# A change to a kernel

A Trainium2 kernel in Tile. Each change is traced through the code before it is run; then its result is given, and at the end why.

## The inputs

From the reference program:

~~~python
D_MODEL = 1024
BATCH = 1
SEQ = 1024
DEPTH = 1
EXPAND = 2
D_MIX = EXPAND * D_MODEL
RET_WIDTH = D_MIX // 2
MLA_WIDTH = D_MIX - RET_WIDTH
RET_V_DIM = 128
RET_QK_DIM = 64
RET_HEADS = RET_WIDTH // RET_V_DIM
MLA_V = 128
MLA_NOPE = 64
MLA_ROPE = 32
MLA_HEADS = MLA_WIDTH // MLA_V
Q_LORA = 384
KV_LORA = 256
CHUNK = 128
Q_BLOCK = 128
ROPE_BASE = 10000.0
EPS = 1e-6
SPLIT_SIZES = (
    RET_HEADS * RET_QK_DIM,
    RET_HEADS * RET_QK_DIM,
    RET_WIDTH,
    RET_WIDTH,
    Q_LORA,
    KV_LORA,
    MLA_ROPE,
    MLA_WIDTH,
)
D_IN = sum(SPLIT_SIZES)
kernel_name = "hybrid_retention_mla_block"
_drawn_inputs = setup_inputs
def setup_inputs(seed: int = 0) -> dict:
    key = jax.random.key(seed)
    ks = jax.random.split(key, 24)
    f32 = jnp.float32
    def nrm(k, shape, scale):
        return jax.random.normal(k, shape, f32) * scale
    def gain(k, shape):
        return 1.0 + 0.02 * jax.random.normal(k, shape, f32)
    x = jax.random.normal(ks[0], (BATCH, SEQ, D_MODEL), f32)
    c = jax.random.normal(ks[1], (BATCH, D_MODEL), f32)
    offsets = jax.random.randint(ks[2], (BATCH, 1), 0, 4096, dtype=jnp.int32)
    positions = jnp.arange(SEQ, dtype=jnp.int32)[None, :] + offsets
    heads = np.arange(RET_HEADS, dtype=np.float32)
    base_logit = jnp.asarray(np.log(2.0 ** (5.0 + heads) - 1.0), f32)
    return {
        "x": x,
        "c": c,
        "positions": positions,
        "norm_w": gain(ks[3], (D_MODEL,)),
        "w_ada": nrm(ks[4], (D_MODEL, 3 * D_MODEL), 0.2 * D_MODEL ** -0.5),
        "b_ada": nrm(ks[5], (3 * D_MODEL,), 0.02),
        "w_in": nrm(ks[6], (D_MODEL, D_IN), D_MODEL ** -0.5),
        "ret_decay_logit_fwd": base_logit + 0.1 * jax.random.normal(ks[7], (RET_HEADS,), f32),
        "ret_decay_logit_bwd": base_logit + 0.1 * jax.random.normal(ks[8], (RET_HEADS,), f32),
        "ret_gn_w": gain(ks[9], (RET_HEADS, RET_V_DIM)),
        "q_norm_w": gain(ks[10], (Q_LORA,)),
        "w_uq": nrm(ks[11], (Q_LORA, MLA_HEADS * (MLA_NOPE + MLA_ROPE)), Q_LORA ** -0.5),
        "kv_norm_w": gain(ks[12], (KV_LORA,)),
        "w_ukv": nrm(ks[13], (KV_LORA, MLA_HEADS * (MLA_NOPE + MLA_V)), KV_LORA ** -0.5),
        "qn_nope_w": gain(ks[14], (MLA_NOPE,)),
        "qn_rope_w": gain(ks[15], (MLA_ROPE,)),
        "kn_nope_w": gain(ks[16], (MLA_NOPE,)),
        "kn_rope_w": gain(ks[17], (MLA_ROPE,)),
        "mla_out_norm_w": gain(ks[18], (MLA_WIDTH,)),
        "w_out": nrm(ks[19], (D_MIX, D_MODEL), D_MIX ** -0.5),
    }
def setup_inputs(seed=0):
    import zlib
    import numpy as np
    out = dict(_drawn_inputs(seed))
    spreads = {}
    factors = {'norm_w': 8.0,
     'b_ada': 3.923,
     'ret_gn_w': 8.0,
     'q_norm_w': 8.0,
     'kv_norm_w': 8.0,
     'qn_nope_w': 8.0,
     'qn_rope_w': 8.0,
     'kn_nope_w': 8.0,
     'kn_rope_w': 8.0,
     'mla_out_norm_w': 8.0}
    for name, (base, spread) in spreads.items():
        noise = np.random.default_rng([zlib.crc32(name.encode()), seed]).standard_normal(out[name].shape)
        drawn = base * np.exp(spread * noise) if base else spread * noise
        out[name] = __import__('jax').numpy.asarray(drawn.astype(out[name].dtype))
    for name, factor in factors.items():
        out[name] = (out[name] * factor).astype(out[name].dtype)
    return out
~~~

## The kernel

This version passes the check below. Parts that the changes do not touch are left out, as marked.

~~~python
from contextlib import ExitStack
import numpy as np
import concourse.bass as bass
import concourse.tile as tile
from concourse import mybir
from concourse.masks import make_identity
F32 = mybir.dt.float32
F32R = mybir.dt.float32r
I32 = mybir.dt.int32
AF = mybir.ActivationFunctionType
ALU = mybir.AluOpType
AX = mybir.AxisListType
PSUM = bass.MemoryType.PSUM
DRAM = bass.MemoryType.DRAM
P = 128
D = 1024
S = 1024
KT = D // P
NT = S // P
H = 8
QL = 384
KL = 256
EPS = 1e-6
MAGIC = 12582912.0
def body(tc, I, O):
    nc = tc.nc
    V, A, G, T, SY = nc.vector, nc.scalar, nc.gpsimd, nc.tensor, nc.sync
    top = ExitStack()
    const = top.enter_context(tc.tile_pool(name="const", bufs=1))
    dram = top.enter_context(tc.tile_pool(name="dram", bufs=1, space=DRAM))
    def ctile(name, cols, dt=F32):
        return const.tile([P, cols], dt, name=name, tag=name)
    sm_in = ctile("small", SMALL_N)
    SY.dma_start(out=sm_in, in_=I["small"])
    pos_i = ctile("pos", NT, I32)
    A.dma_start(out=pos_i, in_=I["pos"])
    (c_sb, nw, bada, lgt, gnw, qnw, kvnw, qk96, rw, monw, rowc, invf, rel) = (
        sm_in[:, o:o + n] for o, n in SMALL.values())
    rel = rel.rearrange("p (a b) -> p a b", a=3)
    ident = ctile("ident", P)
    make_identity(nc, ident)
    ones = ctile("ones", 1)
    V.memset(ones, 1.0)
    neghalf = ctile("neghalf", 24)
    V.memset(neghalf, -0.5)
    epst = ctile("epst", 24)
    V.memset(epst, EPS)
    def rstd(out, ms, n):
        e = const.tile([P, 24], F32, name="rs_e", tag="rs_e", bufs=3)
        G.tensor_tensor(out=e[:, :n], in0=ms, in1=epst[:, :n], op=ALU.add)
        G.tensor_tensor(out=out, in0=e[:, :n], in1=neghalf[:, :n], op=ALU.pow)
    def mm3(out, lh, ll, rh, rl, first, last, **kw):
        T.matmul(out, lh, rh, start=first, stop=False, **kw)
        T.matmul(out, lh, rl, start=False, stop=False, **kw)
        T.matmul(out, ll, rh, start=False, stop=last, **kw)
    p_lat = None
    s_h = ExitStack()
    s_ring = ExitStack()
    p_h = s_h.enter_context(tc.tile_pool(name="ph", bufs=1, side="left", reuse_waits="tile"))
    p_ring = s_ring.enter_context(tc.tile_pool(name="ring", bufs=7, side="right", reuse_waits="tile"))
    def split(raw, shape, tag_h="wh", tag_l="wl", pool=None, eng=G):
        pool = pool or p_ring
        n = raw.shape[1]
        hi = pool.tile([P, n], F32R, name=tag_h, tag=tag_h)
        lo = pool.tile([P, n], F32R, name=tag_l, tag=tag_l)
        A.copy(out=hi, in_=raw)
        eng.tensor_tensor(out=lo, in0=raw, in1=hi, op=ALU.subtract)
        return hi.rearrange(*shape[0], **shape[1]), lo.rearrange(*shape[0], **shape[1])
    def wpage(src, n, k, pool=None, tag="wr", bufs=2):
        raw = (pool or p_ring).tile([P, n], F32, name="wr", tag=tag, bufs=bufs)
        SY.dma_start(out=raw, in_=src)
        return split(raw, (("p (k n) -> p k n",), {"k": k}))
    ps1 = ExitStack()
    pp = ps1.enter_context(tc.tile_pool(name="ps1", bufs=1, space=PSUM, reuse_waits="tile"))
    def acc(n=512):
        return pp.tile([P, n], F32, name="acc", tag="acc", bufs=NACC)
    def sm(n=512):
        return pp.tile([P, n], F32, name="sm", tag="sm", bufs=8 - NACC)
    hh = [p_h.tile([P, S], F32R, name=f"hh{k}", tag=f"hh{k}") for k in range(KT)]
    hl = [p_h.tile([P, S], F32R, name=f"hl{k}", tag=f"hl{k}") for k in range(KT)]
    modg = ctile("modg", KT)
    s_w = [None] * KT
    ts_ = lambda t: slice(t * P, (t + 1) * P)
    rts = ExitStack()
    p_rc = rts.enter_context(tc.tile_pool(name="rc", bufs=1, side="left", reuse_waits="tile"))
    st = ExitStack()
    p_st = st.enter_context(tc.tile_pool(name="start", bufs=1, side="left", reuse_waits="tile"))
    sc_col = ctile("sc_col", KT)
    A.activation(sc_col, c_sb, AF.Silu)
    sc = p_ring.tile([P, D], F32, name="sc", tag="wh")
    def bcast_row(dst, r):
        for half in range(2):
            ps = sm()
            for q in range(4):
                t = half * 4 + q
                T.matmul(ps[:, ts_(q)], r[:, t:t + 1].broadcast_to([P, P]), ident, start=True, stop=True)
            A.copy(out=dst[:, half * 512:(half + 1) * 512], in_=ps)
    bcast_row(sc, sc_col)
    xn = p_st.tile([P, KT, S], F32, name="xn", tag="xn")
    r_x = ctile("r_x", NT)
    msq = ctile("msq", NT)
    def wa_tile(f, pool, tag, bufs):
        wa = pool.tile([P, D], F32, name="wa", tag=tag, bufs=bufs)
        SY.dma_start(out=wa, in_=I["w_ada"][f])
        return wa
    ld = {}
    def load(*what):
        for kind, n in what:
            src = {"s": I["w_ada"][KT + n], "b": I["w_ada"][n], "x": I["x"][ts_(n)], "w": I["w_ret"][0][n % 4]}[kind]
            if kind == "w":
                t_ = p_ring.tile([P, D], F32, name="wr", tag="wr", bufs=2)
            elif kind == "x" and n in WLX:
                t_ = p_ring.tile([P, D], F32, name="xl", tag="wl")
            else:
                t_ = p_st.tile([P, D], F32, name="x", tag="xw", bufs=XW)
            SY.dma_start(out=t_, in_=src)
            ld[kind, n] = t_
    def x_tile(t, bank):
# ... lines 119 to 125 left out
        V.tensor_scalar(out=msq[:, t:t + 1], in0=msq[:, t:t + 1], scalar1=1.0 / D, scalar2=EPS, op0=ALU.mult, op1=ALU.add)
        G.tensor_tensor(out=r_x[:, t:t + 1], in0=msq[:, t:t + 1], in1=neghalf[:, 0:1], op=ALU.pow)
        V.tensor_scalar(out=x_, in0=x_, scalar1=r_x[:, t:t + 1], scalar2=None, op0=ALU.mult)
        for z in range(2):
            ps = bank()
            for q in range(4):
                T.transpose(ps[:, ts_(q)], x_[:, ts_(4 * z + q)], ident)
            dst, src = xn[:, 4 * z:4 * z + 4, ts_(t)], ps.rearrange("p (a b) -> p a b", a=4)
            if z == 0:
# ... lines 135 to 139 left out
    V.scalar_tensor_tensor(out=c1, in0=bada[:, KT:2 * KT], scalar=1.0, in1=nw, op0=ALU.add, op1=ALU.mult)
    def modulation(k):
        mp = p_st.tile([P, 2], F32, name="mp", tag="mp", bufs=3)
        for i, kind in enumerate("sb"):
            wa = ld[kind, k]
            V.scalar_tensor_tensor(out=wa, in0=wa, scalar=1.0, in1=sc, op0=ALU.mult, op1=ALU.mult,
                                   accum_out=mp[:, i:i + 1])
        b1 = p_st.tile([P, 2], F32, name="b1", tag="b1", bufs=3)
        V.scalar_tensor_tensor(out=b1[:, 0:1], in0=mp[:, 0:1], scalar=nw[:, k:k + 1], in1=c1[:, k:k + 1],
                               op0=ALU.mult, op1=ALU.add)
        V.tensor_tensor(out=b1[:, 1:2], in0=mp[:, 1:2], in1=bada[:, k:k + 1], op=ALU.add)
        b1s[k] = b1
    def features(k, half):
        sl = slice(half * 512, half * 512 + 512)
        A.activation(xn[:, k, sl], xn[:, k, sl], AF.Identity, bias=b1s[k][:, 1:2], scale=b1s[k][:, 0:1])
        i0 = A.copy(out=hh[k][:, sl], in_=xn[:, k, sl])
        V.tensor_tensor(out=hl[k][:, sl], in0=xn[:, k, sl], in1=hh[k][:, sl], op=ALU.subtract)
        return i0
    w0, acc0 = [], []
    def w_page(j):
        w0.append(split(ld["w", j], (("p (k n) -> p k n",), {"k": 2}), eng=V))
    def products(k, lo, hi):
        wh, wl = w0[k // 2]
        for t in range(lo, hi):
            mm3(acc0[t], hh[k][:, ts_(t)], hl[k][:, ts_(t)], wh[:, k % 2], wl[:, k % 2], k == 0, k == KT - 1)
    rtmp = p_ring.tile([P, 4, NT, 32], F32, name="rtmp", tag="wh")
    load(*(("x", t) for t in range(4)), ("s", 0), ("b", 0), ("w", 0), *(("x", t) for t in range(4, 8)))
# ... lines 167 to 174 left out
    for t in range(4, 8):
        x_tile(t, sm)
    acc0 += [sm() for _ in range(4)]
    for k in range(KT):
        if k:
            modulation(k)
        if k % 2 == 0 and k + 2 < KT:
            load(("w", k // 2 + 1))
        if 3 <= k + 2 < KT:
            load(("s", k + 2), ("b", k + 2))
        if k and k % 2 == 0:
            w_page(k // 2)
        for half in range(2):
# ... lines 188 to 194 left out
    V.scalar_tensor_tensor(out=lt[0], in0=lgt, scalar=-1.0, in1=lgt, op0=ALU.mult, op1=ALU.max)
    A.activation(lt[1], lt[0], AF.Exp, scale=-1.0)
    V.tensor_scalar(out=lt[2], in0=lt[1], scalar1=2.0, scalar2=None, op0=ALU.add)
    V.reciprocal(out=lt[2], in_=lt[2])
    V.tensor_tensor(out=lt[1], in0=lt[1], in1=lt[2], op=ALU.mult)
    V.tensor_tensor(out=lt[2], in0=lt[1], in1=lt[1], op=ALU.mult)
    V.memset(lt[3], 1.0 / 17.0)
    for m in (15, 13, 11, 9, 7, 5, 3, 1):
        V.tensor_tensor(out=lt[3], in0=lt[3], in1=lt[2], op=ALU.mult)
        V.tensor_scalar(out=lt[3], in0=lt[3], scalar1=1.0 / m, scalar2=None, op0=ALU.add)
    V.tensor_tensor(out=lt[3], in0=lt[3], in1=lt[1], op=ALU.mult)
    V.tensor_scalar(out=lt[4], in0=lgt, scalar1=0.0, scalar2=None, op0=ALU.min)
    V.scalar_tensor_tensor(out=lg, in0=lt[3], scalar=-2.0, in1=lt[4], op0=ALU.mult, op1=ALU.add)
    lgs = ctile("lgs", H)
    V.tensor_copy(out=lgs[0:64], in_=lg[0:64, 0:8])
    V.tensor_copy(out=lgs[64:128], in_=lg[64:128, 8:16])
    gch = ctile("gch", H)
    A.activation(gch, lgs, AF.Exp, scale=128.0)
    kfac = const.tile([P, H, 2], F32, name="kfac", tag="kfac")
    A.activation(kfac[:, :, 0], lg[:, 0:8], AF.Exp, scale=rowc[:, 0:1])
    A.activation(kfac[:, :, 1], lg[:, 8:16], AF.Exp, scale=rowc[:, 1:2])
    V.tensor_scalar(out=kfac, in0=kfac, scalar1=0.125, scalar2=None, op0=ALU.mult)
    qfac = p_rc.tile([P, H, P], F32, name="qfac", tag="qfac")
    mask = p_rc.tile([P, H, P], F32, name="mask", tag="mask")
    after = ExitStack()
    after.enter_context(tc.issue_after(x_last.ins))
    for h in range(H):
        A.activation(qfac[:, h], rel[:, 2], AF.Exp, scale=lgs[:, h:h + 1])
        mt = p_st.tile([P, P], F32, name="mt", tag="mt", bufs=2)
        m2 = p_st.tile([P, P], F32, name="m2", tag="m2", bufs=1)
        V.tensor_scalar(out=m2, in0=rel[:, 1], scalar1=lg[:, 8 + h:9 + h], scalar2=None, op0=ALU.mult)
        V.scalar_tensor_tensor(out=mt, in0=rel[:, 0], scalar=lg[:, h:h + 1], in1=m2, op0=ALU.mult, op1=ALU.add)
        A.activation(mask[:, h], mt, AF.Exp)
    after.close()
    V.tensor_scalar(out=mask, in0=mask, scalar1=0.125, scalar2=None, op0=ALU.mult)
    Cr = const.tile([P, NT, 32], F32, name="Cr", tag="Cr")
    Sr = const.tile([P, NT, 32], F32, name="Sr", tag="Sr")
    posf = ctile("posf", NT)
    V.tensor_copy(out=posf, in_=pos_i)
    ang, nn, nh, yy = (rtmp[:, j] for j in range(4))
    V.tensor_tensor(out=ang, in0=invf.unsqueeze(1).broadcast_to([P, NT, 32]),
                    in1=posf.unsqueeze(2).broadcast_to([P, NT, 32]), op=ALU.mult)
    def rnd(out, in_, scale, magic):
        V.tensor_scalar(out=out, in0=in_, scalar1=scale, scalar2=magic, op0=ALU.mult, op1=ALU.add)
        V.tensor_scalar(out=out, in0=out, scalar1=-magic, scalar2=None, op0=ALU.add)
    def axpy(n, cst):
        V.scalar_tensor_tensor(out=yy, in0=n, scalar=-cst, in1=yy, op0=ALU.mult, op1=ALU.add)
    rnd(nn, ang, float(np.float32(1 / (2 * np.pi))), MAGIC)
    rnd(nh, nn, 1.0, MAGIC * 4096.0)
    V.tensor_tensor(out=nn, in0=nn, in1=nh, op=ALU.subtract)
    rest, parts = TWO_PI, []
    for bits in (9, 21, 33):
        cst = np.floor(rest * 2.0 ** bits) / 2.0 ** bits
        parts.append(float(cst))
        rest -= cst
    parts.append(float(np.float32(rest)))
    V.tensor_copy(out=yy, in_=ang)
    for cst in parts:
        axpy(nh, cst)
        axpy(nn, cst)
    rnd(nn, yy, float(np.float32(1 / (2 * np.pi))), MAGIC)
    two_hi = float(np.float32(TWO_PI))
    axpy(nn, two_hi)
    axpy(nn, TWO_PI - two_hi)
    V.tensor_scalar(out=yy, in0=yy, scalar1=PI_IN, scalar2=-PI_IN, op0=ALU.min, op1=ALU.max)
    after = tc.issue_after(x_last.ins)
    after.__enter__()
    A.activation(Sr, yy, AF.Sin)
    V.scalar_tensor_tensor(out=nn, in0=yy, scalar=-1.0, in1=yy, op0=ALU.mult, op1=ALU.max)
    V.tensor_scalar(out=nn, in0=nn, scalar1=-1.0, scalar2=HALF_PI, op0=ALU.mult, op1=ALU.add)
    A.activation(Cr, nn, AF.Sin)
    after.__exit__(None, None, None)
    st.close()
    p_ret = rts.enter_context(tc.tile_pool(name="ret", bufs=1, side="left", reuse_waits="tile"))
    retD = dram.tile([H, P, S], F32, name="retD")
    mgD = dram.tile([H, P, S], F32, name="mgD")
    rbuf = [p_ret.tile([P, 8, 64], F32, name=f"rb{i}", tag=f"rb{i}") for i in range(2)]
    for b_ in rbuf:
        G.memset(b_, 0.0)
    for g in range(4):
        w = w0 if g == 0 else [wpage(I["w_ret"][g][j], 1024, 2) for j in range(4)]
        vv = []
        ST = p_ret.tile([P, NT, 2, P], F32, name="ST", tag="ST")
        sT = [None] * NT
        qdT = [None] * NT
        for t in range(NT):
            if g == 0 and t < NB0:
                ps = acc0[t]
            else:
                ps = acc()
                for k in range(KT):
                    wh, wl = w[k // 2]
                    mm3(ps, hh[k][:, ts_(t)], hl[k][:, ts_(t)], wh[:, k % 2], wl[:, k % 2], k == 0, k == KT - 1)
            v_ = p_ret.tile([P, 2, P], F32, name="v", tag="v", bufs=9)
            A.copy(out=v_.rearrange("p h d -> p (h d)"), in_=ps[:, 256:512])
            vv.append(v_)
            xq = ps[:, 0:256]
            if g == 0 and NACC <= t < NB0:
                xq = p_ret.tile([P, 256], F32, name="xq", tag="o", bufs=5)
                A.copy(out=xq, in_=ps[:, 0:256])
            xq = xq.rearrange("p (a d) -> p a d", d=32)
            t1 = p_ret.tile([P, 4, 2, 32], F32, name="t1", tag="t1", bufs=2)
            t2 = p_ret.tile([P, 4, 2, 32], F32, name="t2", tag="t2", bufs=2)
            V.tensor_tensor(out=t1.rearrange("p a b d -> p (a b) d"), in0=xq,
                            in1=Cr[:, t:t + 1].broadcast_to([P, 8, 32]), op=ALU.mult)
            V.tensor_tensor(out=t2.rearrange("p a b d -> p (a b) d"), in0=xq,
                            in1=Sr[:, t:t + 1].broadcast_to([P, 8, 32]), op=ALU.mult)
            r_ = rbuf[t % 2]
            rv = r_.rearrange("p (a z) d -> p a z d", z=2)[:, :, 0].rearrange("p a (b d) -> p a b d", b=2)
            G.tensor_tensor(out=rv[:, :, 0], in0=t1[:, :, 0], in1=t2[:, :, 1], op=ALU.subtract)
            G.tensor_tensor(out=rv[:, :, 1], in0=t1[:, :, 1], in1=t2[:, :, 0], op=ALU.add)
            V.tensor_copy(out=r_[:, 1:4:2], in_=r_[:, 0:4:2])
            kd = p_ret.tile([P, 2, 2, 64], F32, name="kd", tag="kd", bufs=2)
            for h in range(2):
                for d in range(2):
                    V.tensor_scalar(out=kd[:, h, d], in0=r_[:, 4 + 2 * h],
                                    scalar1=kfac[:, 2 * g + h, d:d + 1], scalar2=None, op0=ALU.mult)
            tp = sm(512)
            for a in range(4):
                T.transpose(tp[:, ts_(a)], r_[:, 2 * a:2 * a + 2].rearrange("p a b -> p (a b)"), ident)
            qkT_ = p_ret.tile([P, 4, P], F32, name="qkT", tag="qkT", bufs=2)
            A.copy(out=qkT_.rearrange("p a b -> p (a b)"), in_=tp)
            qdT_ = p_ret.tile([P, 2, P], F32, name="qdT", tag="qdT", bufs=8)
            V.tensor_tensor(out=qdT_, in0=tp[:, 0:256].rearrange("p (a b) -> p a b", a=2),
                            in1=qfac[:, 2 * g:2 * g + 2], op=ALU.mult)
            scp = sm(256)
            for h in range(2):
                T.matmul(scp[:, ts_(h)], qkT_[:, 2 + h], qkT_[:, h], start=True, stop=True)
            sT_ = p_ret.tile([P, 2, P], F32, name="sT", tag="sT", bufs=8)
            V.tensor_tensor(out=sT_, in0=scp.rearrange("p (h d) -> p h d", h=2), in1=mask[:, 2 * g:2 * g + 2],
                            op=ALU.mult)
            sT[t], qdT[t] = sT_, qdT_
            kv = sm(256)
            for h in range(2):
                T.matmul(kv[:, ts_(h)], kd[:, h].rearrange("p a b -> p (a b)"), v_[:, h], start=True, stop=True)
            kvv = kv.rearrange("p (h d) -> p h d", h=2)
            if t < NT - 1:
                if t == 0:
                    V.tensor_copy(out=ST[0:64, 1], in_=kvv[0:64])
                else:
                    for h in range(2):
                        V.scalar_tensor_tensor(out=ST[0:64, t + 1, h], in0=ST[0:64, t, h],
                                               scalar=gch[0:64, 2 * g + h:2 * g + h + 1], in1=kvv[0:64, h],
                                               op0=ALU.mult, op1=ALU.add)
            if t > 0:
                A.copy(out=ST[64:128, t - 1], in_=kvv[64:128])
        for t in range(NT - 2, 0, -1):
            for h in range(2):
                V.scalar_tensor_tensor(out=ST[64:128, t - 1, h], in0=ST[64:128, t, h],
                                       scalar=gch[64:128, 2 * g + h:2 * g + h + 1], in1=ST[64:128, t - 1, h],
                                       op0=ALU.mult, op1=ALU.add)
        wg = [wpage(I["w_rg"][g][j], 1024, 4) for j in range(2)]
        sg = p_ret.tile([P, 2, S], F32, name="sg", tag="sg")
        for h in range(2):
            for half in range(2):
                ps = acc()
                for k in range(KT):
                    wh, wl = wg[k // 4]
                    rh = hh[k][:, half * 512:half * 512 + 512]
                    rl = hl[k][:, half * 512:half * 512 + 512]
                    mm3(ps, wh[:, k % 4, ts_(h)], wl[:, k % 4, ts_(h)], rh, rl, k == 0, k == KT - 1)
                A.activation(sg[:, h, half * 512:half * 512 + 512], ps, AF.Silu)
        for half in range(2):
            mv = p_ret.tile([P, 4, 2, 2], F32, name="mv", tag="mv", bufs=2)
            ob = []
            for q in range(4):
                t = half * 4 + q
                op = sm(256)
                lo, hi = (64, 128) if t == 0 else (0, 64) if t == NT - 1 else (0, 128)
                for h in range(2):
                    T.matmul(op[:, ts_(h)], sT[t][:, h], vv[t][:, h], start=True, stop=False)
                    T.matmul(op[:, ts_(h)], qdT[t][lo:hi, h], ST[lo:hi, t, h], start=False, stop=True)
                o_ = p_ret.tile([P, 2, P], F32, name="o", tag="o", bufs=5)
                A.copy(out=o_.rearrange("p h d -> p (h d)"), in_=op)
                for h in range(2):
                    bs = p_ret.tile([P, 6], F32, name="bs", tag="bs", bufs=4)
                    V.bn_stats(out=bs, in_=o_[:, h])
                    V.bn_aggr(out=mv[:, q, h], in_=bs)
                ob.append(o_)
            rst = p_ret.tile([P, 4, 2], F32, name="rst", tag="rst", bufs=2)
            rstd(rst.rearrange("p a b -> p (a b)"), mv[:, :, :, 1].rearrange("p a b -> p (a b)"), 8)
            for q in range(4):
                for h in range(2):
                    V.tensor_scalar(out=ob[q][:, h], in0=ob[q][:, h], scalar1=mv[:, q, h, 0:1],
                                    scalar2=rst[:, q, h:h + 1], op0=ALU.subtract, op1=ALU.mult)
            for h in range(2):
                tp = sm()
                for q in range(4):
                    T.transpose(tp[:, ts_(q)], ob[q][:, h], ident)
                ro = p_ret.tile([P, 512], F32, name="ro", tag="ro", bufs=2)
                V.scalar_tensor_tensor(out=ro, in0=tp, scalar=gnw[:, 2 * g + h:2 * g + h + 1],
                                       in1=sg[:, h, half * 512:half * 512 + 512], op0=ALU.mult, op1=ALU.mult)
                SY.dma_start(out=retD[2 * g + h, :, half * 512:half * 512 + 512], in_=ro)
    def mla_gate(n, pool, tag):
        wg = [wpage(I["w_mg"][n][j], 1024, 4) for j in range(2)]
        for h in range(2):
            for half in range(2):
                ps = acc()
                sl = slice(half * 512, half * 512 + 512)
                for k in range(KT):
                    wh, wl = wg[k // 4]
                    mm3(ps, wh[:, k % 4, ts_(h)], wl[:, k % 4, ts_(h)], hh[k][:, sl], hl[k][:, sl],
                        k == 0, k == KT - 1)
                mo = pool.tile([P, 512], F32, name=tag, tag=tag, bufs=2)
                A.activation(mo, ps, AF.Silu)
                A.dma_start(out=mgD[2 * n + h, :, sl], in_=mo)
    for n in range(MG0):
        mla_gate(n, p_ret, "qkT")
    rts.close()
    s_ck, s_cq = ExitStack(), ExitStack()
    p_ck = s_ck.enter_context(tc.tile_pool(name="latk", bufs=1, side="right", reuse_waits="tile"))
    p_lat = s_cq.enter_context(tc.tile_pool(name="latq", bufs=1, side="right", reuse_waits="tile"))
    lw = ExitStack()
    p_lw = lw.enter_context(tc.tile_pool(name="latw", bufs=1, side="right", reuse_waits="tile"))
    cqh = [p_lat.tile([P, S], F32R, name=f"cqh{j}", tag=f"cqh{j}") for j in range(3)]
    cql = [p_lat.tile([P, S], F32R, name=f"cql{j}", tag=f"cql{j}") for j in range(3)]
    ckh = [p_ck.tile([P, S], F32R, name=f"ckh{j}", tag=f"ckh{j}") for j in range(2)]
    ckl = [p_ck.tile([P, S], F32R, name=f"ckl{j}", tag=f"ckl{j}") for j in range(2)]
    mtab = {}
    for i, (nm, tab) in enumerate((("Cq", Cr), ("Sq", Sr), ("Ck", Cr), ("Sk", Sr))):
        m = p_lat.tile([P, NT, 2, 16], F32, name=nm, tag=nm)
        w_ = rw[:, 32 * (i // 2):32 * (i // 2) + 32].rearrange("p (a d) -> p a d", a=2)
        V.tensor_tensor(out=m, in0=tab[:, :, 0:32:2].unsqueeze(2).broadcast_to([P, NT, 2, 16]),
                        in1=w_.unsqueeze(1).broadcast_to([P, NT, 2, 16]), op=ALU.mult)
        mtab[nm] = m
    krp = p_lat.tile([P, NT, 2, 16], F32, name="krp", tag="krp")
    def mla_rope(out, x, Ct, St, n, pool):
        t1 = pool.tile([P, n, 2, 16], F32, name=f"rp1_{n}", tag=f"rp1_{n}", bufs=2)
        t2 = pool.tile([P, n, 2, 16], F32, name=f"rp2_{n}", tag=f"rp2_{n}", bufs=2)
        V.tensor_tensor(out=t1, in0=x, in1=Ct.unsqueeze(1).broadcast_to([P, n, 2, 16]), op=ALU.mult)
        V.tensor_tensor(out=t2, in0=x, in1=St.unsqueeze(1).broadcast_to([P, n, 2, 16]), op=ALU.mult)
        G.tensor_tensor(out=out[:, :, 0], in0=t1[:, :, 0], in1=t2[:, :, 1], op=ALU.subtract)
        G.tensor_tensor(out=out[:, :, 1], in0=t1[:, :, 1], in1=t2[:, :, 0], op=ALU.add)
    def gate_column():
        sc2 = p_lw.tile([P, D], F32, name="sc2", tag="sc2")
        bcast_row(sc2, sc_col)
        for k in range(KT):
            wa = wa_tile(16 + k, p_lw, "wa", 1)
            V.scalar_tensor_tensor(out=wa, in0=wa, scalar=1.0, in1=sc2, op0=ALU.mult, op1=ALU.mult,
                                   accum_out=modg[:, k:k + 1])
        V.tensor_tensor(out=modg, in0=modg, in1=bada[:, 16:24], op=ALU.add)
    for unit in range(2):
# ... lines 437 to 440 left out
        for half in range(2):
            nrm = []
            if unit == 0 and half == 1:
                gate_column()
            for q in range(4):
                t = half * 4 + q
                ps = acc(n)
                for k in range(KT):
                    wh, wl = w[k // 2]
                    mm3(ps, hh[k][:, ts_(t)], hl[k][:, ts_(t)], wh[:, k % 2], wl[:, k % 2], k == 0, k == KT - 1)
                np_ = len(parts_)
                ss = p_lw.tile([P, 2], F32, name="ss", tag="ss", bufs=2)
                for i, (c0, c1) in enumerate(parts_):
                    jk = p_lw.tile([P, 384], F32, name="jk", tag="jk", bufs=1)
# ... lines 455 to 457 left out
                rr = p_lw.tile([P, 2], F32, name="rr", tag="rr", bufs=2)
                G.tensor_tensor(out=rr[:, :np_], in0=ss[:, :np_], in1=neghalf[:, :np_], op=ALU.pow)
                a_ = p_lw.tile([P, 384], F32, name="cn", tag="cn", bufs=6)
# ... lines 461 to 463 left out
                if unit == 1:
                    mla_rope(krp[:, t:t + 1], a_[:, 256:288].rearrange("p (n a d) -> p n a d", n=1, a=2),
                             mtab["Ck"][:, t], mtab["Sk"][:, t], 1, p_lw)
                nrm.append(a_)
            for j in range(len(his)):
                tp = sm()
                for q in range(4):
                    T.transpose(tp[:, ts_(q)], nrm[q][:, ts_(j)], ident)
                sl = slice(half * 512, half * 512 + 512)
                A.activation(his[j][:, sl], tp, AF.Copy, scale=wts[:, j:j + 1])
                V.scalar_tensor_tensor(out=los[j][:, sl], in0=tp, scalar=wts[:, j:j + 1], in1=his[j][:, sl],
                                       op0=ALU.mult, op1=ALU.subtract)
    for n in range(MG0, 4):
        mla_gate(n, p_lat, "mo")
    lw.close()
    xyD = dram.tile([KT, P, S], F32, name="xyD")
    so = ExitStack()
    p_o = so.enter_context(tc.tile_pool(name="reto", bufs=1, side="right", reuse_waits="tile"))
    ohl = [[p_o.tile([P, S], F32R, name=f"o{n}{k}", tag=f"o{n}{k}") for n in "hl"] for k in range(2)]
    raws = [p_o.tile([P, S], F32, name="wro", tag="wro", bufs=2) for _ in range(2)]
    s_h.close()
    p_o2 = so.enter_context(tc.tile_pool(name="reto2", bufs=1, side="left", reuse_waits="tile"))
    ohl += [[p_o2.tile([P, S], F32R, name=f"o{n}{k}", tag=f"o{n}{k}") for n in "hl"] for k in range(2, KT)]
    oh, ol = zip(*ohl)
    for k in range(KT):
        raw = raws[k] if k < 2 else p_o.tile([P, S], F32, name="wro", tag="wro", bufs=2)
        SY.dma_start(out=raw, in_=retD[k])
        A.copy(out=oh[k], in_=raw)
        eng = V if k % 2 == 0 else G
        eng.tensor_tensor(out=ol[k], in0=raw, in1=oh[k], op=ALU.subtract)
    for f in range(KT):
        wh, wl = wpage(I["w_out"][f][0], 1024, KT)
        for z in range(2):
            sl = slice(z * 512, z * 512 + 512)
            ps = acc() if z == 0 else sm()
            for k in range(KT):
                mm3(ps, wh[:, k], wl[:, k], oh[k][:, sl], ol[k][:, sl], k == 0, k == KT - 1)
            xt = p_o2.tile([P, 512], F32, name="xt", tag="xt", bufs=4)
            SY.dma_start(out=xt, in_=I["xT"][f][:, sl])
            V.scalar_tensor_tensor(out=xt, in0=ps, scalar=modg[:, f:f + 1], in1=xt, op0=ALU.mult, op1=ALU.add)
            A.dma_start(out=xyD[f][:, sl], in_=xt)
# ... lines 505 to 511 left out
    p_v = s_v.enter_context(tc.tile_pool(name="pv", bufs=1, side="left", reuse_waits="tile"))
    p_qk = s_qk.enter_context(tc.tile_pool(name="pqk", bufs=1, side="left", reuse_waits="tile"))
    p_uw = s_uw.enter_context(tc.tile_pool(name="uw", bufs=1, side="left", reuse_waits="tile"))
    vall = p_v.tile([P, H, S], F32, name="vall", tag="vall")
    sqa = p_v.tile([P, S], F32, name="sqa", tag="sqa")
    q4 = [p_qk.tile([P, 4, H, 96], F32, name=f"q4{i}", tag=f"q4{i}") for i in range(2)]
    k4 = [p_qk.tile([P, 4, H, 96], F32, name=f"k4{i}", tag=f"k4{i}") for i in range(2)]
    qs = [q4[t // 4][:, t % 4] for t in range(NT)]
    ks = [k4[t // 4][:, t % 4] for t in range(NT)]
    for t in range(NT):
        ss = p_uw.tile([P, 24], F32, name="ss2", tag="ss2", bufs=2)
        for z in range(2):
            ps = acc(384)
            for j in range(3):
                wh, wl = wuq[j]
                c_ = slice(384 * z, 384 * z + 384)
                mm3(ps, cqh[j][:, ts_(t)], cql[j][:, ts_(t)], wh[:, 0, c_], wl[:, 0, c_], j == 0, j == 2)
            hs = slice(4 * z, 4 * z + 4)
            pv_ = ps.rearrange("p (h d) -> p h d", h=4)
            A.copy(out=qs[t][:, hs], in_=pv_)
            sq = p_ring.tile([P, 4, 96], F32, name="sq2", tag="wr", bufs=2)
# ... lines 533 to 535 left out
        ps = acc()
        for j in range(2):
            wh, wl = wkv[j][0]
            mm3(ps, ckh[j][:, ts_(t)], ckl[j][:, ts_(t)], wh[:, 0, 0:512], wl[:, 0, 0:512], j == 0, j == 1)
        pk = ps.rearrange("p (h d) -> p h d", h=8)
        A.copy(out=ks[t][:, :, 0:64], in_=pk)
        sq = p_ring.tile([P, H, 64], F32, name="sq3", tag="wr", bufs=2)
        A.activation(sq, pk, AF.Square, scale=0.125)
        V.tensor_reduce(out=ss[:, 8:16], in_=sq, op=ALU.add, axis=AX.X)
        V.tensor_scalar(out=ss[:, 0:16], in0=ss[:, 0:16], scalar1=EPS, scalar2=None, op0=ALU.add)
        V.tensor_scalar(out=ss[:, 16:24], in0=ss[:, 16:24], scalar1=2.0, scalar2=EPS, op0=ALU.mult, op1=ALU.add)
        rr = p_uw.tile([P, 24], F32, name="rr2", tag="rr2", bufs=2)
# ... lines 548 to 558 left out
    p_hd = s_hd.enter_context(tc.tile_pool(name="hd", bufs=2, side="left", reuse_waits="tile"))
    sc_ = 96.0 ** -0.5
    def hd_pair(nm):
        return (p_hd.tile([P, S], F32R, name=nm + "h", tag=nm + "h"), p_hd.tile([P, S], F32R, name=nm + "l", tag=nm + "l"))
    def prep(h, bank):
        ops = {}
        def tr(nm, src, col, half):
            def go():
                if half == 0:
                    ops[nm] = hd_pair(nm)
                hi, lo = ops[nm]
                tp = bank()
                for q in range(4):
                    T.transpose(tp[0:96, ts_(q)], src[half * 4 + q][:, h], ident)
                sl = slice(half * 512, half * 512 + 512)
                A.activation(hi[0:96, sl], tp[0:96], AF.Copy, scale=qk96[0:96, col:col + 1])
                V.scalar_tensor_tensor(out=lo[0:96, sl], in0=tp[0:96], scalar=qk96[0:96, col:col + 1],
                                       in1=hi[0:96, sl], op0=ALU.mult, op1=ALU.subtract)
            return go
        def vsplit():
            vh = p_at.tile([P, S], F32R, name="vh", tag="vh", bufs=2)
            vl = p_at.tile([P, S], F32R, name="vl", tag="vl", bufs=2)
            A.copy(out=vh, in_=vall[:, h])
            G.tensor_tensor(out=vl, in0=vall[:, h], in1=vh, op=ALU.subtract)
            ops["v"] = (vh, vl)
        return ops, [tr("k", ks, 1, 0), tr("k", ks, 1, 1), tr("q", qs, 0, 0), tr("q", qs, 0, 1), vsplit]
    early = []
    def early_scores(i):
        (qh, ql), (kh, kl) = cur["q"], cur["k"]
        pr, st_ = early_pr[i], const.tile([P, 8], F32, name="ste", tag="ste", bufs=2)
        halves = []
        for half in range(2):
            sl = slice(half * 512, half * 512 + 512)
            ps = sm()
            mm3(ps, qh[0:96, ts_(i)], ql[0:96, ts_(i)], kh[0:96, sl], kl[0:96, sl], True, True)
            V.tensor_reduce(out=st_[:, half:half + 1], in_=ps, op=ALU.max, axis=AX.X)
            halves.append((ps, sl))
        V.tensor_scalar(out=st_[:, 2:3], in0=st_[:, 0:1], scalar1=st_[:, 1:2], scalar2=-sc_, op0=ALU.max, op1=ALU.mult)
        for half, (ps, sl) in enumerate(halves):
            A.activation(pr[:, sl], ps, AF.Exp, bias=st_[:, 2:3], scale=sc_, accum_out=st_[:, 3 + half:4 + half])
        V.tensor_tensor(out=st_[:, 5:6], in0=st_[:, 3:4], in1=st_[:, 4:5], op=ALU.add)
        V.reciprocal(out=st_[:, 6:7], in_=st_[:, 5:6])
        G.tensor_scalar(out=pr, in0=pr, scalar1=st_[:, 6:7], scalar2=0.0, op0=ALU.mult, op1=ALU.add)
        early.append(pr)
    early_pr = [p_hd.tile([P, S], F32, name="epr", tag="q" + nm) for nm in "hl"]
    cur, todo = prep(0, sm)
    for p_ in todo[:4]:
        p_()
    for z, c0, n, h0 in ((0, 512, 256, 0), (1, 0, 512, 2), (1, 512, 256, 6)):
        if h0 in EARLY:
            early_scores(EARLY.index(h0))
        for t in range(NT):
            ps = acc(n)
            for j in range(2):
                wh, wl = wkv[j][z]
                mm3(ps, ckh[j][:, ts_(t)], ckl[j][:, ts_(t)], wh[:, 0, c0:c0 + n], wl[:, 0, c0:c0 + n], j == 0, j == 1)
            A.copy(out=vall[:, h0:h0 + n // P, ts_(t)], in_=ps.rearrange("p (h d) -> p h d", d=P))
    s_ck.close()
# ... lines 617 to 619 left out
    p_at = at.enter_context(tc.tile_pool(name="att", bufs=1, side="right", reuse_waits="tile"))
    pps = at.enter_context(tc.tile_pool(name="ps2", bufs=2, space=PSUM, reuse_waits="tile"))
    todo[4]()
    def pt_bank():
        return pps.tile([P, 512], F32, name="pt", tag="pt", bufs=PT)
    def scores(ops, i):
        (qh, ql), (kh, kl) = ops["q"], ops["k"]
        sp = pps.tile([P, S], F32, name="sp", tag="sp")
        for half in range(2):
            sl = slice(half * 512, half * 512 + 512)
            mm3(sp[:, sl], qh[0:96, ts_(i)], ql[0:96, ts_(i)], kh[0:96, sl], kl[0:96, sl], True, True)
        st_ = p_at.tile([P, 4], F32, name="st", tag="st", bufs=4)
        V.tensor_reduce(out=st_[:, 0:1], in_=sp, op=ALU.max, axis=AX.X)
        V.tensor_scalar(out=st_[:, 1:2], in0=st_[:, 0:1], scalar1=-sc_, scalar2=None, op0=ALU.mult)
        pr = p_at.tile([P, S], F32, name="pr", tag="pr", bufs=2 + SKEW)
        A.activation(pr, sp, AF.Exp, bias=st_[:, 1:2], scale=sc_, accum_out=st_[:, 2:3])
        V.reciprocal(out=st_[:, 3:4], in_=st_[:, 2:3])
        G.tensor_scalar(out=pr, in0=pr, scalar1=st_[:, 3:4], scalar2=0.0, op0=ALU.mult, op1=ALU.add)
        return pr
    pbuf = {}
    def turn(pr, i):
        if i % 2 == 0:
            pbuf["h"] = [p_at.tile([P, 4, 256], F32R, name="ph", tag="ph", bufs=4) for _ in range(2)]
            pbuf["l"] = [p_at.tile([P, 4, 256], F32R, name="pl", tag="pl", bufs=4) for _ in range(2)]
        ph, pl = pbuf["h"], pbuf["l"]
        c_ = slice((i % 2) * P, (i % 2) * P + P)
        for half in range(2):
            tp = pt_bank()
            for q in range(4):
                T.transpose(tp[:, ts_(q)], pr[:, ts_(half * 4 + q)], ident)
            tv = tp.rearrange("p (a b) -> p a b", a=4)
            A.copy(out=ph[half][:, :, c_], in_=tv)
            V.tensor_tensor(out=pl[half][:, :, c_], in0=tv, in1=ph[half][:, :, c_], op=ALU.subtract)
    def values(ops, h, i):
        vh, vl = ops["v"]
        ph, pl = pbuf["h"], pbuf["l"]
        po = pps.tile([P, 256], F32, name="po", tag="po", bufs=PO)
        for j in range(NT):
            mm3(po, vh[:, ts_(j)], vl[:, ts_(j)], ph[j // 4][:, j % 4], pl[j // 4][:, j % 4], j == 0, j == NT - 1)
        sl = slice(256 * (i // 2), 256 * (i // 2) + 256)
        if h < H - 1:
            A.copy(out=vall[:, h, sl], in_=po)
            return
        sq = p_at.tile([P, 256], F32, name="sqh", tag="sqh", bufs=2)
        A.activation(sq, po, AF.Square)
        V.scalar_tensor_tensor(out=vall[:, h, sl], in0=po, scalar=monw[:, h:h + 1], in1=last["mg"][:, sl],
                               op0=ALU.mult, op1=ALU.mult)
        hi, lo = last["uh"]
        A.copy(out=hi[:, sl], in_=vall[:, h, sl])
        V.tensor_tensor(out=lo[:, sl], in0=vall[:, h, sl], in1=hi[:, sl], op=ALU.subtract)
        V.tensor_tensor(out=sqa[:, sl], in0=sqa[:, sl], in1=sq, op=ALU.add)
    def head_end(h):
        if h == 0:
            A.activation(sqa, vall[:, h], AF.Square)
        elif h < H - 1:
            sq = p_at.tile([P, S], F32, name="sqh", tag="sqh", bufs=2)
            G.tensor_tensor(out=sq, in0=vall[:, h], in1=vall[:, h], op=ALU.mult)
            G.tensor_tensor(out=sqa, in0=sqa, in1=sq, op=ALU.add)
        if h < H - 1:
            mg = p_at.tile([P, S], F32, name="mg", tag="mg", bufs=2)
            SY.dma_start(out=mg, in_=mgD[h])
            V.tensor_scalar(out=mg, in0=mg, scalar1=monw[:, h:h + 1], scalar2=None, op0=ALU.mult)
            G.tensor_tensor(out=vall[:, h], in0=vall[:, h], in1=mg, op=ALU.mult)
    uh, w3, last = {}, {}, {}
    def usplit(h, hi, lo, eng):
        def go():
            A.copy(out=hi, in_=vall[:, h])
            eng.tensor_tensor(out=lo, in0=vall[:, h], in1=hi, op=ALU.subtract)
            uh[h] = (hi, lo)
        return go
    def w3page(f):
        def go():
            raw = p_at.tile([P, D], F32, name="mg", tag="mg", bufs=2)
            SY.dma_start(out=raw, in_=I["w_out"][f][1])
            hi, lo = w3h[:, f % 3], w3l[:, f % 3]
            A.copy(out=hi, in_=raw)
            G.tensor_tensor(out=lo, in0=raw, in1=hi, op=ALU.subtract)
            w3[f] = (hi, lo)
        return go
    def last_begin():
        last["mg"] = p_at.tile([P, S], F32, name="mg", tag="mg", bufs=2)
        SY.dma_start(out=last["mg"], in_=mgD[H - 1])
    heads, queue = {0: cur}, []
    for n in range(H * NT + SKEW):
        h, i = divmod(n, NT)
        if n < H * NT:
            if i == 0 and h + 1 < H:
                heads[h + 1], todo = prep(h + 1, pt_bank)
            elif i == 0:
                u3h = p_qk.tile([P, 3, S], F32R, name="u3h", tag="q40")
                u3l = p_qk.tile([P, 3, S], F32R, name="u3l", tag="q41")
                w3h = p_qk.tile([P, 3, D], F32R, name="w3h", tag="k40")
                w3l = p_qk.tile([P, 3, D], F32R, name="w3l", tag="k41")
                todo = [w3page(0), usplit(0, *hd_pair("k"), G), usplit(1, *hd_pair("q"), V), w3page(1),
                        usplit(2, u3h[:, 0], u3l[:, 0], V), usplit(3, u3h[:, 1], u3l[:, 1], G)]
                last_begin()
                uh[H - 1] = last["uh"] = (u3h[:, 2], u3l[:, 2])
            pr = early[n] if n < len(EARLY) else scores(heads[h], i)
        if n >= SKEW:
            lh, li, lp = queue.pop(0)
            turn(lp, li)
            if li % 2:
# ... lines 722 to 724 left out
        if n < H * NT:
            for at_, go in zip(PREP_0 if h == 0 else PREP_AT if h + 1 < H else range(1, NT), todo):
                if at_ == i:
                    go()
            queue.append((h, i, pr))
    usplit(4, p_at.tile([P, S], F32R, name="vh", tag="vh", bufs=2), p_at.tile([P, S], F32R, name="vl", tag="vl", bufs=2), G)()
    usplit(5, *hd_pair("k"), G)()
    usplit(6, *hd_pair("q"), V)()
    rb3 = sqa
    def branch_norm():
        ssq = pps.tile([P, 256], F32, name="po", tag="po", bufs=PO)
# ... lines 736 to 738 left out
        V.tensor_scalar(out=ms3, in0=ssq[:, 0:NT], scalar1=1.0 / 1024, scalar2=EPS, op0=ALU.mult, op1=ALU.add)
        r3 = ctile("r3", NT)
        G.tensor_tensor(out=r3, in0=ms3, in1=neghalf[:, :NT], op=ALU.pow)
        for z in range(2):
            ps = pt_bank()
            for q in range(4):
                t = 4 * z + q
                T.matmul(ps[:, ts_(q)], r3[:, t:t + 1].broadcast_to([P, P]), ident, start=True, stop=True)
            A.copy(out=rb3[:, z * 512:z * 512 + 512], in_=ps)
    for f in range(KT):
# ... lines 749 to 751 left out
        if f == KT - 1:
            out = [pt_bank()[:, 0:256] for _ in range(3)] + [pps.tile([P, 256], F32, name="po", tag="po", bufs=PO)]
        elif f % 3 == 2:
            out = [pt_bank(), pt_bank()]
        else:
            ys = pps.tile([P, S], F32, name="sp", tag="sp")
# ... lines 758 to 760 left out
        for y, sl in zip(out, cols):
            for k in range(H):
                uh_, ul_ = uh[k]
                mm3(y, hi[:, ts_(k)], lo[:, ts_(k)], uh_[:, sl], ul_[:, sl], k == 0, k == H - 1)
        if f == 0:
            branch_norm()
        for y, sl in zip(out, cols):
            xt = p_at.tile([P, n], F32, name="pl", tag="pl", bufs=4)
            SY.dma_start(out=xt, in_=xyD[f][:, sl])
            yt = p_at.tile([P, n], F32, name="pr", tag="pr", bufs=2 + SKEW)
            V.tensor_tensor(out=yt, in0=y, in1=rb3[:, sl], op=ALU.mult)
            V.scalar_tensor_tensor(out=xt, in0=yt, scalar=modg[:, f:f + 1], in1=xt, op0=ALU.mult, op1=ALU.add)
            SY.dma_start(out=O["out"][ts_(f), sl], in_=xt)
    at.close()
    s_hd.close()
    s_qk.close()
    s_v.close()
    top.close()
SMALL, SMALL_N = {}, 0
for _n, _w in (("c", KT), ("norm_w", KT), ("b_ada", 24), ("logits", 16), ("gn_w", H), ("q_norm_w", 3), ("kv_norm_w", 2),
               ("qk96", 2), ("rope_w", 64), ("mla_out_norm_w", H), ("rowc", 8), ("invf", 32), ("rel", 3 * P)):
    SMALL[_n] = (SMALL_N, _w)
    SMALL_N += _w
PT, PO, SKEW = 3, 1, 2
PREP_AT = (0, 1, 3, 5, 6)
PREP_0 = (2, 4, 5, 6, 6)
NB0, NACC, XW = 8, 4, 8
WLX = (6, 7)
XDVE, KACT = (3, 6), 1
MG0 = 2
EARLY = (2, 6)
TWO_PI = 2 * np.pi
PI_IN = 3.1415925
HALF_PI = float(np.float32(np.pi / 2))
def layout(x, c, positions, norm_w, w_ada, b_ada, w_in, ret_decay_logit_fwd, ret_decay_logit_bwd, ret_gn_w,
           q_norm_w, w_uq, kv_norm_w, w_ukv, qn_nope_w, qn_rope_w, kn_nope_w, kn_rope_w, mla_out_norm_w, w_out):
    col = lambda a: np.ascontiguousarray(a.reshape(-1, P).T)
    i = np.arange(P, dtype=np.float32)
    a = {}
    a["x"] = x[0]
    a["xT"] = x[0].T.reshape(KT, P, S)
    a["c"] = col(c[0])
    a["pos"] = col(positions[0])
    a["norm_w"] = col(norm_w)
    a["b_ada"] = col(b_ada)
    a["w_ada"] = w_ada.T.reshape(24, P, D)
    a["logits"] = np.broadcast_to(np.concatenate([ret_decay_logit_fwd, ret_decay_logit_bwd]), (P, 16))
    a["gn_w"] = ret_gn_w.T
    a["q_norm_w"] = col(q_norm_w)
    a["kv_norm_w"] = col(kv_norm_w)
    one = np.ones(32, np.float32)
    a["qk96"] = np.stack([np.concatenate([qn_nope_w, one, one]), np.concatenate([kn_nope_w, one, one])], 1)
    a["rope_w"] = np.broadcast_to(np.concatenate([qn_rope_w, kn_rope_w]), (P, 64))
# ... lines 814 to 825 left out
    a["rel"] = rel.reshape(P, 3 * P)
    a["small"] = np.concatenate([a.pop(n) for n in SMALL], 1)
    q, k, v, g = (w_in[:, s:e] for s, e in ((0, 512), (512, 1024), (1024, 2048), (2048, 3072)))
    cq, ckv, mg = w_in[:, 3072:3456], w_in[:, 3456:3744], w_in[:, 3744:]
# ... lines 830 to 841 left out
    a["w_out"] = w_out.reshape(2, KT, P, KT, P).transpose(3, 0, 2, 1, 4).reshape(KT, 2, P, D)
    return {n: np.ascontiguousarray(m) for n, m in a.items()}
def kernel(**inputs):
    import concourse.bacc as bacc
    from concourse.bass_utils import run_bass_kernel_spmd
    arrays = layout(**{n: np.asarray(a) for n, a in inputs.items()})
    nc = bacc.Bacc("TRN2", target_bir_lowering=False, num_devices=1)
    ins = {n: nc.dram_tensor(n, a.shape, mybir.dt.from_np(a.dtype), kind="ExternalInput").ap()
           for n, a in arrays.items()}
    outs = {"out": nc.dram_tensor("out", (D, S), F32, kind="ExternalOutput").ap()}
    with tile.TileContext(nc, schedule_with_timeline_sim=True) as tc:
        body(tc, ins, outs)
    r = run_bass_kernel_spmd(nc, [arrays], core_ids=[0])
    return np.ascontiguousarray(r.results[0]["out"].T)[None]
~~~

## The check

Each version is built for the chip and then run in the instruction-level simulator with its race detector on. The run must end, and the outputs must be finite and agree with the reference within bounds. A version can fail by a data race, a semaphore race, a deadlock, NaN or inf, wrong values, a read of memory that it has not written, or a refusal by the build. The simulator fills memory that was never written with NaN and refuses most reads of bytes that still belong to an earlier tile. Tile gives a tile its slot at its first write; tiles of one tag take their slots in the order in which the code first writes them, while other ready work may be reordered; a deadlock over slots is found when the kernel is built. The race detector takes semaphore waits and drains, with what follows from them, as order. Queue order serves between TensorE's matmuls and transposes, except in the row-tile case below; on another engine it does not order a compute instruction's write after an earlier compute instruction's read, whatever the distance. It also counts as data races, when nothing orders them, two engines on one PSUM bank and 32-partition quadrant, reads included; two matmuls from different row tiles of one tiling mode into one bank and quadrant; and two Pool instructions in which different Q7 cores both read or both write the same 16 partitions, the cores being counted from each operand's start partition. A wait on an engine's compute instruction covers its earlier compute instructions. Most reads of SBUF or PSUM bytes last written under another tensor's name are refused, padding included.

## Change 1, to the kernel above

~~~diff
--- before.py
+++ after.py
@@ -52,7 +52,7 @@
     def mm3(out, lh, ll, rh, rl, first, last, **kw):
         T.matmul(out, lh, rh, start=first, stop=False, **kw)
         T.matmul(out, lh, rl, start=False, stop=False, **kw)
-        T.matmul(out, ll, rh, start=False, stop=last, **kw)
+        return T.matmul(out, ll, rh, start=False, stop=last, **kw)
     p_lat = None
     s_h = ExitStack()
     s_ring = ExitStack()
@@ -271,6 +271,10 @@
     rbuf = [p_ret.tile([P, 8, 64], F32, name=f"rb{i}", tag=f"rb{i}") for i in range(2)]
     for b_ in rbuf:
         G.memset(b_, 0.0)
+    pending = []
+    def turn_outputs(last):
+        with tc.issue_after(last.ins):
+            pending.pop(0)()
     for g in range(4):
         w = w0 if g == 0 else [wpage(I["w_ret"][g][j], 1024, 2) for j in range(4)]
         vv = []
@@ -284,7 +288,9 @@
                 ps = acc()
                 for k in range(KT):
                     wh, wl = w[k // 2]
-                    mm3(ps, hh[k][:, ts_(t)], hl[k][:, ts_(t)], wh[:, k % 2], wl[:, k % 2], k == 0, k == KT - 1)
+                    last = mm3(ps, hh[k][:, ts_(t)], hl[k][:, ts_(t)], wh[:, k % 2], wl[:, k % 2], k == 0, k == KT - 1)
+                if pending and t == PEND:
+                    turn_outputs(last)
             v_ = p_ret.tile([P, 2, P], F32, name="v", tag="v", bufs=9)
             A.copy(out=v_.rearrange("p h d -> p (h d)"), in_=ps[:, 256:512])
             vv.append(v_)
@@ -345,16 +351,17 @@
                                        op0=ALU.mult, op1=ALU.add)
         wg = [wpage(I["w_rg"][g][j], 1024, 4) for j in range(2)]
         sg = p_ret.tile([P, 2, S], F32, name="sg", tag="sg")
-        for h in range(2):
+        def gate(h):
             for half in range(2):
                 ps = acc()
                 for k in range(KT):
                     wh, wl = wg[k // 4]
                     rh = hh[k][:, half * 512:half * 512 + 512]
                     rl = hl[k][:, half * 512:half * 512 + 512]
-                    mm3(ps, wh[:, k % 4, ts_(h)], wl[:, k % 4, ts_(h)], rh, rl, k == 0, k == KT - 1)
+                    last = mm3(ps, wh[:, k % 4, ts_(h)], wl[:, k % 4, ts_(h)], rh, rl, k == 0, k == KT - 1)
                 A.activation(sg[:, h, half * 512:half * 512 + 512], ps, AF.Silu)
-        for half in range(2):
+            return last
+        def outputs(half):
             mv = p_ret.tile([P, 4, 2, 2], F32, name="mv", tag="mv", bufs=2)
             ob = []
             for q in range(4):
@@ -377,14 +384,21 @@
                 for h in range(2):
                     V.tensor_scalar(out=ob[q][:, h], in0=ob[q][:, h], scalar1=mv[:, q, h, 0:1],
                                     scalar2=rst[:, q, h:h + 1], op0=ALU.subtract, op1=ALU.mult)
-            for h in range(2):
-                tp = sm()
-                for q in range(4):
-                    T.transpose(tp[:, ts_(q)], ob[q][:, h], ident)
-                ro = p_ret.tile([P, 512], F32, name="ro", tag="ro", bufs=2)
-                V.scalar_tensor_tensor(out=ro, in0=tp, scalar=gnw[:, 2 * g + h:2 * g + h + 1],
-                                       in1=sg[:, h, half * 512:half * 512 + 512], op0=ALU.mult, op1=ALU.mult)
-                SY.dma_start(out=retD[2 * g + h, :, half * 512:half * 512 + 512], in_=ro)
+            def finish():
+                for h in range(2):
+                    tp = sm()
+                    for q in range(4):
+                        T.transpose(tp[:, ts_(q)], ob[q][:, h], ident)
+                    ro = p_ret.tile([P, 512], F32, name="ro", tag="ro", bufs=2)
+                    V.scalar_tensor_tensor(out=ro, in0=tp, scalar=gnw[:, 2 * g + h:2 * g + h + 1],
+                                           in1=sg[:, h, half * 512:half * 512 + 512], op0=ALU.mult, op1=ALU.mult)
+                    SY.dma_start(out=retD[2 * g + h, :, half * 512:half * 512 + 512], in_=ro)
+            pending.append(finish)
+        gate(0)
+        outputs(0)
+        last = gate(1)
+        turn_outputs(last)
+        outputs(1)
     def mla_gate(n, pool, tag):
         wg = [wpage(I["w_mg"][n][j], 1024, 4) for j in range(2)]
         for h in range(2):
@@ -393,8 +407,10 @@
                 sl = slice(half * 512, half * 512 + 512)
                 for k in range(KT):
                     wh, wl = wg[k // 4]
-                    mm3(ps, wh[:, k % 4, ts_(h)], wl[:, k % 4, ts_(h)], hh[k][:, sl], hl[k][:, sl],
-                        k == 0, k == KT - 1)
+                    last = mm3(ps, wh[:, k % 4, ts_(h)], wl[:, k % 4, ts_(h)], hh[k][:, sl], hl[k][:, sl],
+                               k == 0, k == KT - 1)
+                if pending and h:
+                    turn_outputs(last)
                 mo = pool.tile([P, 512], F32, name=tag, tag=tag, bufs=2)
                 A.activation(mo, ps, AF.Silu)
                 A.dma_start(out=mgD[2 * n + h, :, sl], in_=mo)
@@ -788,6 +804,7 @@
 WLX = (6, 7)
 XDVE, KACT = (3, 6), 1
 MG0 = 2
+PEND = 1
 EARLY = (2, 6)
 TWO_PI = 2 * np.pi
 PI_IN = 3.1415925
~~~

### Trace

**Step 1. The hunks, in order.**
- `mm3` now returns its third matmul. No operand changes.
- `pending = []` and `turn_outputs(last)` are new: the oldest closure is popped and run under `tc.issue_after(last.ins)`.
- Product loop: `last = mm3(...)`, and at `t == PEND` in the `else` branch a pending closure runs. It touches `sm` banks, tag `ro` and DRAM `retD`.
- The gate loop becomes `gate(h)`, which returns its last matmul. It touches `acc`, `sg` and `wg`.
- The output loop becomes `outputs(half)`. Its last part becomes `finish()`, appended to `pending`. It reads `ob`, `sg`, `gnw`, `g` and `half`, and writes `retD`.
- New order per group: `gate(0)`, `outputs(0)`, `gate(1)`, `turn_outputs`, `outputs(1)`.
- `mla_gate`: a pending closure runs at `h == 1`.
- `PEND = 1`.

**Step 2. Is the value returned by `mm3` usable?** `turn_outputs` needs `last.ins`. The passing code uses `x_last.ins`, but where `x_last` is bound is not printed; `features` returns the result of `A.copy`, an engine call of the same kind as `T.matmul`. Inside `mm3`, `last` is the boolean parameter and the return is the call's result, so there is no shadowing. In `body`, `last` is later rebound by `uh, w3, last = {}, {}, {}`; `values` first runs after that, so it sees the dictionary. In `gate` and `mla_gate`, `last` is local. Nothing wrong here.

**Step 3. When does each closure run?** By hand:
- g=0: NB0 is 8, so `g == 0 and t < NB0` holds for every t and the `else` branch is never entered. `gate(0)`; `outputs(0)` appends F(0,0); `gate(1)`; `turn_outputs` pops F(0,0); `outputs(1)` appends F(0,1).
- g=1, t=0: `t == PEND` is false. At t=1, `pending` holds F(0,1), and it is popped. Afterwards F(1,0) runs within the group and F(1,1) stays.
- g=2, t=1 pops F(1,1); g=3, t=1 pops F(2,1); after the loop F(3,1) stays.
- `mla_gate(0, ...)`: h=0 skips; h=1, half=0 pops F(3,1). MG0 is 2, so this happens before `rts.close()`.

Every closure runs exactly once and `pending` ends empty.

**Step 4. Do the slots permit the delay?** `ob` tiles have tag `o`, five buffers, four held. F(g,0) is emitted before `outputs(1)` first writes an `o` tile, and F(g,1) at t=1 of the next group, before that group's `outputs(0)`. The `xq` tiles on tag `o` occur only at g=0, t 4 to 7, before any `outputs`. `mv` and `rst` have two buffers and are not read by `finish`. `sg` has one buffer: the next group's `sg` is first written in its `gate(0)`, after t=1 has emitted the reads. `tp` takes two `sm` slots of four in code order, each freed by its own `scalar_tensor_tensor`. No cycle of slots appears.

**Step 5. Does the added edge contradict a data edge?** `issue_after` adds an edge from the instruction `last` to those the block traces on the same engine, here the TensorE transposes. `last` is emitted earlier and depends on none of them: it uses weights, `hh`, `hl` and an `acc` bank. The transposes read `ob`, complete once group g's outputs are normalised. There is no cycle.

**Step 6. Which values do the names in `finish` have when it runs?** `ob` and `half` are locals of one call of `outputs`, so each `finish` keeps its own. `sg` and `g` are different: they are variables of `body`, and `def finish():` has no default argument that fixes them. Python looks them up at the call.

For `sg`: at t=1 of the next group, `sg = p_ret.tile(...)` has not yet been reached, so it still names the earlier group's tile. That one is right.

For `g`: `for g in range(4)` has already advanced. The question is what this does to
`SY.dma_start(out=retD[2 * g + h, :, half * 512:half * 512 + 512], in_=ro)`
and to `scalar=gnw[:, 2 * g + h:2 * g + h + 1]`.

**Step 7. The DRAM rows, by hand.** Closures with half=0 run inside their own group, so columns 0 to 511 of rows 0 to 7 are written correctly. Closures with half=1, columns 512 to 1023:
- F(0,1) runs with g=1: it writes rows 2 and 3, with gains of heads 2 and 3.
- F(1,1) runs with g=2: rows 4 and 5.
- F(2,1) runs with g=3: rows 6 and 7.
- F(3,1) runs after the loop, where g is still 3: rows 6 and 7 again, overwriting the previous write, correctly.

So rows 0 and 1, columns 512 to 1023, get no write at all. Rows 2 to 5 hold another group's data in that half.

**Step 8. Is anything else a writer of those bytes, and who reads them?** `retD` is allocated once, `dram.tile([H, P, S], F32, name="retD")`, and the printed lines contain no other write to it; the left-out ranges near its use concern the latent units and later phases, and are not guessed at. The readers are
`SY.dma_start(out=raw, in_=retD[k])` for k = 0 to 7.
At k=0 the whole row of [128, 1024] is fetched, 512 columns of which were never written. The check's own words say such memory is filled with NaN and a read of memory not written is a failure. `A.copy(out=oh[k], in_=raw)` would then spread it to the `w_out` products, where each sum over k takes in k=0 and k=1.

**Step 9. Could another fault be met earlier?** The double write of rows 6 and 7 is two DMAs to one DRAM tile. Two DMAs are not ordered by their queue, as the Trainium skill's page "DMA: Bandwidth & Descriptors" states; a wait on the first's completion is needed. Tile tracks write-after-write on a tile and emits the waits, and `retD` is a Tile tile, so this closes. The index stays at most 2·3+1 = 7, so no access is out of bounds. Operands are legal: `tp` is the only PSUM input of the Vector instruction in `finish`, and Pool touches no PSUM there.

**Step 10. Weighing.** The order, slot and bank questions close. One fault remains and does not depend on the schedule: the late lookup of `g` in `finish` leaves half of `retD` rows 0 and 1 unwritten, and the read of `retD[0]` precedes any comparison of outputs. Rows 2 to 5 would also be wrong values, but those show only at the end. NaN further on is the consequence of the same read, so it ranks second. The forecast is that the build succeeds and the run fails on the read of unwritten DRAM.

Verdict before the run: it reads memory that it has not written, or goes out of bounds (chance of passing: 2 in 100).

### Result

The version produced NaN or inf.

~~~text
NonfiniteError: retD_748 has 65536 nan elements, 50%
~~~

## Trying a fix

Steps 6 to 8 found it. The message's 65536 elements are 128 partitions times 512 columns, 50% of the [128, 1024] page `retD[0]`, left unwritten because F(0,1) looks up `g` late. `finish` must keep its group's `g`; `sg`, likewise looked up late, is bound with it.

~~~diff
--- before.py
+++ after.py
@@ -385,5 +385,5 @@
                     V.tensor_scalar(out=ob[q][:, h], in0=ob[q][:, h], scalar1=mv[:, q, h, 0:1],
                                     scalar2=rst[:, q, h:h + 1], op0=ALU.subtract, op1=ALU.mult)
-            def finish():
+            def finish(g=g, sg=sg):
                 for h in range(2):
                     tp = sm()
~~~

Defaults are evaluated while `outputs(half)` runs in its own group, so the eight closures write each of the 8 pages of `retD` in both halves exactly once, with matching `gnw` columns. `sg` names the same tile as before, so slots and instruction counts stay unchanged. The failing run stopped at a `retD` page, so a race or wrong value met later could still show; nothing printed points to one. Chance of passing: 94 in 100.

The patched version passed the check.

The pass confirms the cause: binding `g` ends the NaN, and no race or wrong value hidden behind it showed; the patched version was not run on a chip. The patch cures the fault and gives up nothing of the change. Binding `sg` was not tested alone and was not needed. The paragraph before the patch names "page `retD[0]`"; the count alone fits `retD[1]` equally, but both pages are loaded by `SY` into tiles of tag `wro`, which take their slots in the order in which the code first writes them, so k = 0 is read first. No printed line needs the same repair.

## Why change 1 failed

The rule comes from the code: a Python closure looks up an enclosing variable when it is called, so a function that is run in a later iteration writes with that iteration's index. In the kernel before the change, the same write ran inside its own iteration, with `g` current, and that protected both the rows and the `gnw` gains. A chip would be harmed too: the code leaves columns 512 to 1023 of rows 0 and 1 unwritten and puts the halves of groups 0 and 1 in the rows of the next group (not run).

The trace in hindsight. The forecast had the right cause and the right tile, but not the kind of failure: the verdict was a read of unwritten memory, and the result is NaN or inf, which step 10 ranked second. Steps 6 and 7 found the cause, and the row counts of step 7 hold. The ranking in step 10 proves false: the unwritten half was reported as NaN elements. The result settles step 8's doubt about left-out lines as far as this read goes: half of the block read was still NaN. Step 2 left open where `x_last` is bound, and the run built past it. Wrong values in rows 2 to 5, also named in step 10, could not show, because the run stopped at the NaN; the patched version binds `g` and does not have them. The double write of step 9 disappears there for the same reason.

To carry over. When a change wraps part of a loop body in a function and calls it later, list each enclosing variable that the function reads without binding and that is rebound between the definition and the call. Evaluate the indices and the tiles that the function uses with the values at the call.
